# A change to a kernel

A Trainium2 kernel in raw Bass. Each change is traced through the code before it is run; then its result is given, and at the end why.

## The inputs

From the reference program:

~~~python
D_MODEL = 1024
BATCH = 1
SEQ = 1024
DEPTH = 1
DEC_BATCH = 8
DEC_SEQ = 16
PAST_LEN = 1024
CHUNK = 64
A_PAST_CHUNKS = 8
A_BAND = A_PAST_CHUNKS + 1
A_REACH = A_PAST_CHUNKS * CHUNK
N_HEADS_A = 8
HEAD_DIM_A = 64
WIDTH_A = N_HEADS_A * HEAD_DIM_A
REL_CLIP = 128
N_HEADS_B = 4
HEAD_DIM_B = 128
WIDTH_B = N_HEADS_B * HEAD_DIM_B
CONV_W = 4
B_CONV_DIM = 3 * WIDTH_B
N_HEADS_X = 4
HEAD_DIM_X = D_MODEL // N_HEADS_X
N_MEM = 256
D_FF = 2816
EPS = 1e-6
OFF_A = 0
OFF_B = OFF_A + 3 * WIDTH_A
OFF_Z = OFF_B + B_CONV_DIM
OFF_BETA = OFF_Z + WIDTH_B
OFF_DECAY = OFF_BETA + N_HEADS_B
OFF_GATE = OFF_DECAY + N_HEADS_B
N_IN = OFF_GATE + 2 * D_MODEL
kernel_name = 'hybrid_stream_band_attn_gated_delta_step'
~~~

The reference program's inputs, by name, type and shape:

~~~text
x_prompt: float32 [1, 1024, 1024]
x_sample: float32 [8, 16, 1024]
cache_a_k: float32 [1, 8, 512, 8, 64]
cache_a_v: float32 [1, 8, 512, 8, 64]
state_b_conv: float32 [1, 8, 3, 1536]
state_b_s: float32 [1, 8, 4, 128, 128]
cache_mem_k: float32 [1, 8, 256, 4, 256]
cache_mem_v: float32 [1, 8, 256, 4, 256]
mem_prompt: float32 [1, 256, 1024]
ffn1_norm: float32 [1, 1024]
ffn1_w_gate: float32 [1, 1024, 2816]
ffn1_w_up: float32 [1, 1024, 2816]
ffn1_w_down: float32 [1, 2816, 1024]
mix_norm: float32 [1, 1024]
w_in: float32 [1, 1024, 5640]
a_rel_bias: float32 [1, 8, 257]
b_conv_w: float32 [1, 4, 1536]
b_a_log: float32 [1, 4]
b_dt_bias: float32 [1, 4]
b_out_norm: float32 [1, 128]
w_branch_a: float32 [1, 512, 1024]
w_branch_b: float32 [1, 512, 1024]
w_mix_out: float32 [1, 1024, 1024]
xattn_norm: float32 [1, 1024]
mem_norm: float32 [1, 1024]
xattn_wq: float32 [1, 1024, 1024]
xattn_wk: float32 [1, 1024, 1024]
xattn_wv: float32 [1, 1024, 1024]
xattn_wo: float32 [1, 1024, 1024]
ffn2_norm: float32 [1, 1024]
ffn2_w_gate: float32 [1, 1024, 2816]
ffn2_w_up: float32 [1, 1024, 2816]
ffn2_w_down: float32 [1, 2816, 1024]
final_norm: float32 [1024]
~~~

## The kernel

This version passes the check below. Parts that the changes do not touch are left out, as marked.

~~~python
from contextlib import ExitStack
import numpy as np
import concourse.bass as bass
from concourse import mybir
F32 = mybir.dt.float32
F32R = mybir.dt.float32r
ALU = mybir.AluOpType
ACT = mybir.ActivationFunctionType
AX_X = mybir.AxisListType.X
P = 128
D = 1024
KD = D // P
SEQ = 1024
DB, DS = 8, 16
T = SEQ + DB * DS
NT_TILES = T // P
THIRD = T // 3
FF = 2816
NFF = FF // P
# ... lines 20 to 30 left out
NPS = 4
class Counter:
    def __init__(self, nc, ctx, name):
        self.sem = ctx.enter_context(nc.semaphore(name))
        self.base = 0
        self.at_stage = []
    def at(self, k):
        return self.base + k
# ... lines 39 to 42 left out
def last_use(j, turn):
    same = sharing(j, turn)
    at = same.index(j)
    return (0, same[at - 1]) if at else (1, same[-1])
def load_units(sp, k, first, turns, turn, at_turn=None, then=None):
# ... lines 48 to 60 left out
    if turns > 1:
        with sp.Fori(1, turns) as i:
# ... lines 63 to 67 left out
    for j in range(k.ahead):
        users = sharing(j, turn) or [turn - 1]
        sp.wait_ge(k.unit_split.sem, k.unit_split.at(turn * (turns - 1) + users[-1] + 1))
        sp.dma_start(k.w_raw[j][:, :], k.units[first + turns * turn + j]).then_inc(k.raw_landed[j].sem, 16)
def units_ahead(k):
    return min(RING, k.turn_sizes[k.phase + 1]) if k.phase + 1 < len(k.turn_sizes) else 0
def split_units(pool, k, turns, jobs, first=None, left=None):
    turn = len(jobs)
    first = first or jobs
    def one(i, j):
        s, same = slot(j, turn), sharing(j, turn)
        back, last = last_use(j, turn)
        if not (isinstance(i, int) and i < back):
            used = first if isinstance(i, int) else jobs
            pool.wait_ge(k.dense_done.sem, k.dense_done.at(jobs[-1] * i + (used[last] - jobs[-1] * back)))
        elif left:
            pool.wait_ge(k.dense_done.sem, k.dense_done.at(left[s]))
        pool.wait_ge(k.raw_landed[s].sem, k.raw_landed[s].at(16 * len(same) * i + 16 * (same.index(j) + 1)))
        pool.tensor_tensor(k.w_hi[s][:, :], k.w_raw[s][:, :], k.zero[:, 0:1].to_broadcast([P, D]), ALU.add)\
            .then_inc(k.unit_hi.sem, 1)
        pool.wait_ge(k.unit_hi.sem, k.unit_hi.at(turn * i + (j + 1)))
        pool.tensor_tensor(k.w_lo[s][:, :], k.w_raw[s][:, :], k.w_hi[s][:, :].bitcast(F32),
                           ALU.subtract).then_inc(k.unit_split.sem, 1)
    for j in range(turn):
        if j or not k.split_ahead:
            one(0, j)
    if turns > 1:
        with pool.Fori(1, turns) as i:
            for j in range(turn):
                one(i, j)
    k.split_ahead = units_ahead(k) > 0
    if k.split_ahead:
        users = sharing(0, turn)
        pool.wait_ge(k.dense_done.sem, k.dense_done.at(jobs[-1] * (turns - 1) + jobs[users[-1]]))
        pool.wait_ge(k.raw_landed[0].sem, k.raw_landed[0].at(16 * len(users) * turns + 16))
        pool.tensor_tensor(k.w_hi[0][:, :], k.w_raw[0][:, :], k.zero[:, 0:1].to_broadcast([P, D]), ALU.add)\
            .then_inc(k.unit_hi.sem, 1)
        pool.wait_ge(k.unit_hi.sem, k.unit_hi.at(turns * turn + 1))
        pool.tensor_tensor(k.w_lo[0][:, :], k.w_raw[0][:, :], k.w_hi[0][:, :].bitcast(F32),
                           ALU.subtract).then_inc(k.unit_split.sem, 1)
def product(pe, out, tiles, n0, n1, between=None):
    last = len(tiles) - 1
    for part in range(3):
        if part == 1 and between:
            between()
        for i, (wh, wl, xh, xl) in enumerate(tiles):
            mm = pe.matmul(out, wl if part == 2 else wh, (xl if part == 1 else xh)[:, n0:n1],
                           start=(part == 0 and i == 0), stop=(part == 2 and i == last))
    return mm
def units_done(k, turns, turn):
    for u in range(turn):
        k.raw_landed[slot(u, turn)].base += 16 * turns
    for sig in (k.unit_hi, k.unit_split):
        sig.base += turns * turn
    k.next_unit += turns * turn
    k.phase += 1
class Stage:
    def __init__(self, k, sync, gpsimd, tensor, scalar, vector):
        self.k, self.number, self.phase, self.first_unit = k, len(k.stages), k.phase, k.next_unit
        self.sync, self.gpsimd, self.tensor, self.scalar, self.vector = sync, gpsimd, tensor, scalar, vector
        for c in k.counters:
            c.at_stage.append(c.base)
        k.stages.append(self)
    def enter(self):
        k = self.k
        for c in k.counters:
            c.base = c.at_stage[self.number]
        k.phase, k.next_unit = self.phase, self.first_unit
        k.ahead = min(RING, k.turn_sizes[self.phase]) if 0 < self.phase < len(k.turn_sizes) else 0
        k.split_ahead = self.phase > 1
        return self
def run_stages(nc, *stages):
    with nc.Block() as block:
        @block.sync
        def _(sp):
            for s in stages:
                s.enter().sync(sp)
        @block.gpsimd
        def _(pool):
            for s in stages:
                s.enter().gpsimd(pool)
        @block.tensor
        def _(pe):
            for s in stages:
                s.enter().tensor(pe)
        @block.scalar
        def _(act):
            for s in stages:
                s.enter().scalar(act)
        @block.vector
        def _(dve):
            for s in stages:
                s.enter().vector(dve)
class Filler:
    PIECES = 3 * KD
    def __init__(self, main, units, plan, ahead=0):
        self.main, self.units, self.plan, self.ahead = main, units, plan, ahead
        self.count = 3 * units
        assert sum(plan) == self.count * self.PIECES, sum(plan)
    def jobs(self):
        return tuple(3 * (u + 1) for u in range(self.main + self.units))
    def products(self, k, pe, i, place, xh, xl):
        turn, per_turn = self.main + self.units, 3 * (self.main + self.units)
        first = sum(self.plan[:place])
        for m in range(first, first + self.plan[place]):
            g, r = 3 * self.main + m // self.PIECES, m % self.PIECES
            u, n, part, c = g // 3, g % 3, r // KD, r % KD
            if r == 0:
                if n == 0:
                    pe.wait_ge(k.unit_split.sem, k.unit_split.at(turn * i + (turn * self.ahead + u + 1)))
                pe.wait_ge(k.evacuated.sem, k.evacuated.at(per_turn * i + (per_turn * self.ahead + g + 1)))
            w = (k.w_lo if part == 2 else k.w_hi)[slot(u, turn)]
            mm = pe.matmul(k.ps[g % 2][:, 0:THIRD], w[:, c * P:(c + 1) * P],
                           (xl if part == 1 else xh)[:, c, n * THIRD:(n + 1) * THIRD], start=(r == 0),
                           stop=(r == self.PIECES - 1))
            if r == self.PIECES - 1:
                mm.then_inc(k.dense_done.sem, 1)
    def finished(self, place, places=1):
        a = sum(self.plan[:place])
        b = sum(self.plan[:place + places])
        return [3 * self.main + g for g in range(self.count) if a < (g + 1) * self.PIECES <= b]
def ffn_phase(nc, k, name, norm, x, xh, xl, work, tail, bias_rows=None, memory=None):
    turns = NFF // 2
    h_hi = nc.alloc_sbuf_tensor_at(name + "_h_hi", [P, 2, T], F32R, offset=work)
    h_lo = nc.alloc_sbuf_tensor_at(name + "_h_lo", [P, 2, T], F32R, offset=work + 8 * T)
    gate = nc.alloc_sbuf_tensor_at(name + "_gate", [P, 3, THIRD], F32, offset=work + 16 * T)
# ... lines 194 to 208 stand in the diff
        def turn(i):
            order = order_of(i)
            for g, (u, n) in enumerate(order):
                if n == 0:
                    pe.wait_ge(k.unit_split.sem, k.unit_split.at(6 * i + (u + 1)))
                if order is by_third and u == 0:
                    norm.wait_split(pe, n)
                if memory and isinstance(i, int) and i == 0:
                    memory.bank_free(pe, g)
                if g < NPS:
                    pe.wait_ge(k.x_added.sem, k.x_added.at(24 * i + (g + 1)))
# ... lines 220 to 226 stand in the diff
                          xh[:, c, :], xl[:, c, :]) for c in range(KD)]
                mm = product(pe, k.ps[g % NPS][:, 0:THIRD], tiles, n * THIRD, (n + 1) * THIRD,
                             (lambda: norm.total(pe, 2)) if order is by_third and g == 2 else None)
                mm.then_inc(k.dense_done.sem, 1)
                if order is by_third and g == 1:
                    norm.sums(pe, 2)
                if memory and isinstance(i, int) and i == 0 and g == 0:
                    memory.turn_last(pe)
            g = 12
            pe.wait_ge(k.unit_split.sem, k.unit_split.at(6 * i + 6))
            for n in range(3):
                pe.wait_ge(k.h_ready.sem, k.h_ready.at(6 * i + (3 + n + 1)))
                for d in range(KD):
                    if g >= 12 + NPS:
                        pe.wait_ge(k.x_added.sem, k.x_added.at(24 * i + (g - 12 + 1)))
                    elif g == 12:
                        pe.wait_ge(k.gate_ready.sem, k.gate_ready.at(6 * i + 6))
                    else:
                        pe.wait_ge(k.gate_used.sem, k.gate_used.at(6 * i + (g - 13 + 4 + 3)))
                    tiles = [(k.w_hi[1 + c][:, d * P:(d + 1) * P], k.w_lo[1 + c][:, d * P:(d + 1) * P],
                              h_hi[:, c, :], h_lo[:, c, :]) for c in range(2)]
                    mm = product(pe, k.ps[g % NPS][:, 0:THIRD], tiles, n * THIRD, (n + 1) * THIRD)
                    mm.then_inc(k.dense_done.sem, 1)
                    g += 1
                    if isinstance(i, int) and i == LAST and n >= 1 and d == 4:
                        tail.sums(pe, n - 1)
                    if isinstance(i, int) and i == LAST and n >= 1 and d == 5:
                        tail.total(pe, n - 1)
        if memory:
            memory.norm_split(pe)
        turn(0)
        with pe.Fori(1, LAST) as i:
            turn(i)
        turn(LAST)
# ... lines 261 to 273 stand in the diff
            memory.norm_split(act)
        if bias_rows:
            bias_rows.load(act)
        if norm:
            norm.square(act, 2)
            norm.gather(act, 2)
            norm.root(act, 2)
            norm.upper(act, 2)
        if bias_rows:
            act.wait_ge(k.unit_split.sem, k.unit_split.at(3))
            bias_rows.store(act)
        turn(0)
        with act.Fori(1, turns) as i:
            turn(i)
        if bias_rows:
            bias_rows.stored(act)
        if memory:
            memory.stored(act)
        act.preload_act_table_set("natural_log_exp_and_others")
        third_added(0)
        tail.square(act, 0)
        tail.gather(act, 0)
        tail.root(act, 0)
        third_added(1)
        tail.square(act, 1)
        if tail.out is None:
            tail.upper(act, 0)
        tail.gather(act, 1)
        tail.root(act, 1)
    def vector(dve):
        def turn(i):
            at = {un: g for g, un in enumerate(order_of(i))}
            for c in range(2):
                for n in range(3):
                    g = at[2 * c + 1, n]
# ... lines 309 to 315 stand in the diff
                        .then_inc(k.gate_used.sem, 1)
                    dve.wait_ge(k.hid_made.sem, k.hid_made.at(6 * i + (j + 1)))
                    dve.wait_ge(k.gate_used.sem, k.gate_used.at(6 * i + (j + 1 + 3)))
                    dve.tensor_tensor(h_lo[:, c, cols], hid[:, j % 2, :], h_hi[:, c, cols].bitcast(F32),
                                      ALU.subtract).then_inc(k.h_ready.sem, 1)
            g = 12
            for n in range(3):
                for d in range(KD):
                    dve.wait_ge(k.dense_done.sem, k.dense_done.at(JOBS * i + (g + 1)))
                    xs = x[:, d, n * THIRD:(n + 1) * THIRD]
                    dve.scalar_tensor_tensor(out=xs, in0=k.ps[g % NPS][:, 0:THIRD], scalar=0.5, in1=xs,
                                             op0=ALU.mult, op1=ALU.add).then_inc(k.x_added.sem, 1)
                    g += 1
                    if isinstance(i, int) and i == LAST and 12 + 13 < g <= 12 + 21:
                        tail.scale_chunk(dve, 0, g - 26)
                        if g == 33 and tail.out is None:
                            tail.lower_both(dve, 0)
        if norm:
            norm.scale(dve, 2)
            norm.lower_both(dve, 2)
        if bias_rows:
            bias_rows.spread(dve)
        turn(0)
        with dve.Fori(1, LAST) as i:
            turn(i)
        turn(LAST)
    stage = Stage(k, sync, gpsimd, tensor, scalar, vector)
    units_done(k, turns, 6)
    if norm:
        norm.done()
    k.dense_done.base += JOBS * turns
    k.x_added.base += 24 * turns
    for sig in (k.gate_used, k.gate_ready, k.hid_made, k.h_ready):
        sig.base += 6 * turns
    return stage
class NormSignals:
    def __init__(self, k, name):
        self.nsq, self.ntotal = k.counter(name + "_squared"), k.counter(name + "_total")
        self.nparts, self.ngathered = k.counter(name + "_parts"), k.counter(name + "_gathered")
        self.nln, self.nrinv = k.counter(name + "_ln"), k.counter(name + "_rinv")
        self.nscaled, self.nhi = k.counter(name + "_scaled"), k.counter(name + "_upper")
        self.nsplit = [k.counter(f"{name}_lower{h}") for h in range(2)]
        self.nout = [k.counter(f"{name}_stored{b}") for b in range(2)]
class Norm:
    def __init__(self, nc, k, signals, name, x, gains, hi, lo, work, width, cols, squares_at,
                 rinv_at=None, out=None):
        self.k, self.s, self.x, self.gains, self.hi, self.lo, self.out = k, signals, x, gains, hi, lo, out
        self.nb, self.width = width // cols, cols
        self.tmp = nc.alloc_sbuf_tensor_at(name + "_tmp", [P, 2, KD, cols], F32, offset=work)
        self.rinv = nc.alloc_sbuf_tensor_at(name + "_rinv", [P, 2, cols], F32,
                                            offset=work + 8 * KD * cols if rinv_at is None else rinv_at)
        self.squares = nc.alloc_sbuf_tensor_at(name + "_squares", [P, KD, width], F32, offset=squares_at)
    def cols(self, n):
        return slice(n * self.width, (n + 1) * self.width)
    def square(self, act, n):
        s = self.s
        for h in range(2):
            c = slice(4 * h, 4 * h + 4)
            act.activation(self.squares[:, c, self.cols(n)], self.x[:, c, self.cols(n)], ACT.Square)\
                .then_inc(s.nsq.sem, 1)
    def sums(self, pe, n):
        k, s = self.k, self.s
        for c in range(KD):
            if c % 4 == 0:
                pe.wait_ge(s.nsq.sem, s.nsq.at(2 * n + c // 4 + 1))
            r = 32 * (c % 4)
            mm = pe.matmul(k.ps[4 + n][r:r + 32, 0:self.width], k.ones[:, 0:32], self.squares[:, c, self.cols(n)],
                           start=(c < 4), stop=(c >= 4), tile_position=(0, r))
        mm.then_inc(s.nparts.sem, 1)
    def total(self, pe, n):
        k, s = self.k, self.s
        pe.wait_ge(s.ngathered.sem, s.ngathered.at(n + 1))
        pe.matmul(k.ps[4 + n][:, 0:self.width], k.ones[:, :], self.rinv[:, n % 2, :], start=True, stop=True)\
            .then_inc(s.ntotal.sem, 1)
    def gather(self, act, n):
        k, s = self.k, self.s
        act.wait_ge(s.nparts.sem, s.nparts.at(n + 1))
        if n >= 2:
            act.wait_ge(s.nscaled.sem, s.nscaled.at(2 * (n - 1)))
        act.activation(self.rinv[:, n % 2, :], k.ps[4 + n][:, 0:self.width], ACT.Copy).then_inc(s.ngathered.sem, 1)
# ... lines 396 to 472 left out
def last_norm_phase(nc, k, norm):
# ... lines 474 to 484 left out
    def scalar(act):
        act.wait_ge(k.x_added.sem, k.x_added.at(NPS))
# ... lines 487 to 495 left out
class Core:
    def __init__(self, nc, ctx):
# ... lines 498 to 500 left out
        at = (nc.sbuf_base + 63) // 64 * 64
# ... lines 502 to 514 left out
        self.ps = [self.psum[:, b, :] for b in range(8)]
        self.raw_landed = [self.counter(f"raw_landed{s}") for s in range(RING)]
        self.unit_hi, self.unit_split = self.counter("unit_hi"), self.counter("unit_split")
        self.dense_done, self.evacuated = self.counter("dense_done"), self.counter("evacuated", 2)
        self.gate_ready, self.gate_used = self.counter("gate_ready"), self.counter("gate_used", 3)
        self.hid_made, self.h_ready = self.counter("hid_made"), self.counter("h_ready")
        self.x_added = self.counter("x_added", NPS)
# ... lines 522 to 625 left out
def attention_phase(nc, k, norm, decay, xh, xl, x, x_to, work):
    at = [work]
# ... lines 628 to 633 left out
    at[0] = work + 4 * KD * T
# ... lines 635 to 651 left out
    STEPS, SAMPLE, FULL = len(TILES), TILES.index(None), 4
# ... lines 653 to 666 left out
    def sync(sp):
        decay.load(sp)
        def store_x():
            sp.wait_ge(k.x_added.sem, k.x_added.at(NPS))
# ... lines 671 to 673 left out
    def gpsimd(pool):
        split_units(pool, k, PAIRS, filler.jobs(), (7, 8) + filler.jobs()[2:], (0, 0, 0))
    def tensor(pe):
# ... lines 677 to 753 left out
        def job(i, g, u, n, between=None):
# ... lines 755 to 759 left out
            product(pe, k.ps[g % ND][:, 0:THIRD], tiles, n * THIRD, (n + 1) * THIRD, between)\
                .then_inc(k.dense_done.sem, 1)
        def first_jobs():
            for n in range(3):
                norm.wait_split(pe, n)
                if n == 1:
                    pe.wait_ge(k.x_added.sem, k.x_added.at(NPS))
# ... lines 767 to 804 left out
    def scalar(act):
        def evacuate(i, g):
            act.wait_ge(k.dense_done.sem, k.dense_done.at(DONE * i + (g + 1)))
# ... lines 808 to 846 left out
        def take(i, g, u, n):
            act.wait_ge(k.dense_done.sem, k.dense_done.at(DONE * i + (g + 1)))
# ... lines 849 to 924 left out
        act.wait_ge(k.x_added.sem, k.x_added.at(NPS))
# ... lines 926 to 1061 left out
    for s_, n in ((k.dense_done, DONE), (k.evacuated, DONE), (k.v_turned, 2), (k.vn_ready, 2), (k.scored, STEPS),
# ... lines 1063 to 1085 left out
        at = [SBUF_END - 4 * (NM * P + DB) - 3 * 4 * KD * 8 - 32 * 3 - 736 - 3 * 160]
# ... lines 1087 to 1204 left out
def delta_phase(nc, k, decay, xh, xl, work):
    at = [work]
# ... lines 1207 to 1262 left out
    def gpsimd(pool):
        split_units(pool, k, HB, (3, 6, 9, 12))
# ... lines 1265 to 1415 left out
    def scalar(act):
        def evacuate(i, place):
            evacuate_these(i, filler.finished(place))
        def evacuate_these(i, products):
            for g in products:
                act.wait_ge(k.dense_done.sem, k.dense_done.at(12 * i + (g + 1)))
# ... lines 1422 to 1427 left out
        def silu_row(c, n, landed):
            act.wait_ge(k.pad_landed[c].sem, k.pad_landed[c].at(landed))
            act.activation(pad[:, c, :], pad[:, c, :], ACT.Silu).then_inc(k.silued.sem, 1)
# ... lines 1431 to 1449 left out
        def turn(i, final):
# ... lines 1451 to 1494 left out
            act.activation(z[:, :], z[:, :], ACT.Silu).then_inc(k.silued.sem, 1)
# ... lines 1496 to 1680 left out
    for sig, n in ((k.evacuated, 12), (k.dense_done, 12), (k.squared, 9), (k.lned, 9), (k.sq_summed, 9), (k.rooted, 9),
# ... lines 1682 to 1714 left out
def memory_phase(nc, k, own_norm, norm, xh, xl, work, end):
# ... lines 1716 to 1726 left out
    def gpsimd(pool):
        for j in range(UNITS):
            s = slot(j, UNITS)
            pool.wait_ge(k.unit_hi.sem, k.unit_hi.at(j + 1))
            if j >= RING:
                pool.wait_ge(k.dense_done.sem, k.dense_done.at(last_use(j, UNITS)[1] + 1))
            pool.tensor_tensor(k.w_lo[s][:, :], k.w_raw[s][:, :], k.w_hi[s][:, :].bitcast(F32), ALU.subtract)\
                .then_inc(k.unit_split.sem, 1)
    def tensor(pe):
# ... lines 1736 to 1744 left out
        for j in range(UNITS):
# ... lines 1746 to 1750 left out
            product(pe, k.ps[j % 2][:, 0:NMEM], tiles, 0, NMEM).then_inc(k.dense_done.sem, 1)
# ... lines 1752 to 1755 left out
    def scalar(act):
        def unit_upper(j):
            s = slot(j, UNITS)
            act.wait_ge(k.raw_landed[s].sem, k.raw_landed[s].at(16 * (sharing(j, UNITS).index(j) + 1)))
            if j >= RING:
                act.wait_ge(k.dense_done.sem, k.dense_done.at(last_use(j, UNITS)[1] + 1))
# ... lines 1762 to 1766 left out
        for j in range(UNITS + 1):
            if j + 2 < UNITS:
                unit_upper(j + 2)
            if j < UNITS:
                act.wait_ge(k.dense_done.sem, k.dense_done.at(j + 1))
# ... lines 1772 to 1793 left out
    for sig in (k.dense_done, k.evacuated, k.turned, k.pt_ready):
# ... lines 1795 to 1825 left out
def merge_phase(nc, k, sources, yh, yl, hi, lo, work, stage):
# ... lines 1827 to 1832 left out
    JOBS = len(order)
# ... lines 1834 to 1839 left out
    def gpsimd(pool):
        split_units(pool, k, 1, used_after(order, 2))
    def tensor(pe):
        for j, (m, n) in enumerate(order):
# ... lines 1844 to 1847 left out
            for ab in range(2):
# ... lines 1849 to 1852 left out
                product(pe, k.ps[2 * (j % 2) + ab][:, 0:THIRD], tiles, n * THIRD, (n + 1) * THIRD)\
                    .then_inc(k.dense_done.sem, 1)
    def scalar(act):
# ... lines 1856 to 1869 left out
        for j in range(JOBS):
            if j == RING:
                third_upper(act, k, st, yh, 2)
            if j + 1 < JOBS:
# ... lines 1874 to 1876 left out
            if j + 2 < JOBS:
                load(j + 2)
    def vector(dve):
        third_lower(dve, k, st, yh, yl, 0)
        third_lower(dve, k, st, yh, yl, 1)
        for j in range(JOBS):
            if j == RING:
                third_lower(dve, k, st, yh, yl, 2)
            dve.wait_ge(k.dense_done.sem, k.dense_done.at(2 * j + 2))
# ... lines 1886 to 1899 left out
    k.dense_done.base += 2 * JOBS
    for sig in (k.merged, k.gated, k.gate_sigmoid, k.merged_hi, k.merged_split):
        sig.base += JOBS
    for b in range(2):
        k.kv_slot[b].base += 16 * JOBS
    return stage
def residual_phase(nc, k, x, xh, xl, tail, sources=None, work=None, x_from=None):
# ... lines 1907 to 1918 left out
    def gpsimd(pool):
        split_units(pool, k, 1, used_after(order, 1))
    def tensor(pe):
        for j, (m, n) in enumerate(order):
# ... lines 1923 to 1930 left out
            product(pe, k.ps[j % NPS][:, 0:THIRD], tiles, n * THIRD, (n + 1) * THIRD,
                    (lambda: tail.total(pe, SUMMED[j - 1])) if j - 1 in SUMMED else None).then_inc(k.dense_done.sem, 1)
            if j in SUMMED:
                tail.sums(pe, SUMMED[j])
    def scalar(act):
# ... lines 1936 to 1945 left out
        for n in range(2):
            act.wait_ge(k.x_added.sem, k.x_added.at(NPS + 3 * BACK + RING * (n + 1)))
# ... lines 1948 to 1951 left out
        act.wait_ge(k.x_added.sem, k.x_added.at(NPS + 3 * KD))
    def vector(dve):
# ... lines 1954 to 1956 left out
        for j, (m, n) in enumerate(order):
            if sources and j == RING:
                third_lower(dve, k, st, xh, xl, 2)
            dve.wait_ge(k.dense_done.sem, k.dense_done.at(j + 1))
# ... lines 1961 to 1963 left out
            dve.tensor_tensor(xs, xs, k.ps[j % NPS][:, 0:THIRD], ALU.add).then_inc(k.x_added.sem, 1)
# ... lines 1965 to 1975 left out
    for sig in (k.dense_done, k.x_added):
        sig.base += len(order)
    return stage
def cross_phase(nc, k, norm, xh, xl, room1, room2):
    at = {1: room1, 2: room2}
# ... lines 1981 to 2000 left out
    def gpsimd(pool):
        split_units(pool, k, HX, (5, 6), None, (-1, 0, -2))
    def tensor(pe):
# ... lines 2004 to 2049 left out
        for g in range(6):
# ... lines 2051 to 2059 left out
            product(pe, k.ps[g % 2][:, 0:THIRD], tiles, n * THIRD, (n + 1) * THIRD,
                    (lambda: norm.total(pe, 2)) if g == 2 else None).then_inc(k.dense_done.sem, 1)
# ... lines 2062 to 2086 left out
    def scalar(act):
        def evacuate(i, g, ahead):
            u, n = (g // 3, g % 3) if ahead else (g % 2, g // 2)
            act.wait_ge(k.dense_done.sem, k.dense_done.at(6 * i + (6 * ahead + g + 1)))
# ... lines 2091 to 2211 left out
    for sig, n in ((k.dense_done, 6), (k.evacuated, 6), (k.scored, STEPS), (k.maxed, STEPS), (k.score_read, STEPS),
# ... lines 2213 to 2375 left out
~~~

## The check

Each version is built for the chip and then run in the instruction-level simulator with its race detector on. The run must end, and the outputs must be finite and agree with the reference within bounds. A version can fail by a data race, a semaphore race, a deadlock, NaN or inf, wrong values, a read of memory that it has not written, or a refusal by the build. The simulator fills memory that was never written with NaN and refuses most reads of bytes that still belong to an earlier tile.

## Change 1, to the kernel above

~~~diff
--- before.py
+++ after.py
@@ -194,15 +194,17 @@
     hid = nc.alloc_sbuf_tensor_at(name + "_hid", [P, 2, THIRD], F32, offset=work + 20 * T)
     JOBS = 36
     by_unit = [(u, n) for u in range(4) for n in range(3)]
-    by_third = [(u, n) for n in range(3) for u in range(2)] + by_unit[6:]
+    by_third = [(u, n) for n in range(3) for u in range(3)] + by_unit[9:]
     LAST = turns - 1
     def order_of(i):
         return by_third if norm and isinstance(i, int) and i == 0 else by_unit
+    def gates_of(i):
+        return [(u // 2, n) for u, n in order_of(i) if u % 2 == 0]
     def sync(sp):
         load_units(sp, k, k.next_unit, turns, 6)
     def gpsimd(pool):
         if norm:
-            split_units(pool, k, turns, (3, 6, 9, 12, 36, 36), (5, 6, 9, 12, 36, 36), (-1, 0, -2))
+            split_units(pool, k, turns, (3, 6, 9, 12, 36, 36), (7, 8, 9, 12, 36, 36), (-1, 0, -2))
         else:
             split_units(pool, k, turns, (3, 6, 9, 12, 36, 36), None, (-3, 0, -1))
     def tensor(pe):
@@ -220,7 +222,7 @@
                 else:
                     u0, n0 = order[g - NPS]
                     if u0 % 2 == 0:
-                        pe.wait_ge(k.gate_ready.sem, k.gate_ready.at(6 * i + (u0 // 2 * 3 + n0 + 1)))
+                        pe.wait_ge(k.gate_ready.sem, k.gate_ready.at(6 * i + (gates_of(i).index((u0 // 2, n0)) + 1)))
                     else:
                         pe.wait_ge(k.gate_used.sem, k.gate_used.at(6 * i + (u0 // 2 * 3 + n0 + 1 + 3)))
                 tiles = [(k.w_hi[u % RING][:, c * P:(c + 1) * P], k.w_lo[u % RING][:, c * P:(c + 1) * P],
@@ -261,13 +263,11 @@
     def scalar(act):
         def turn(i):
             at = {un: g for g, un in enumerate(order_of(i))}
-            for c in range(2):
-                for n in range(3):
-                    g = at[2 * c, n]
-                    act.wait_ge(k.dense_done.sem, k.dense_done.at(JOBS * i + (g + 1)))
-                    act.wait_ge(k.gate_used.sem, k.gate_used.at(6 * i + (3 * c + n + 1)))
-                    act.activation(gate[:, n, :], k.ps[g % NPS][:, 0:THIRD], ACT.Silu)\
-                        .then_inc(k.gate_ready.sem, 1)
+            for c, n in gates_of(i):
+                g = at[2 * c, n]
+                act.wait_ge(k.dense_done.sem, k.dense_done.at(JOBS * i + (g + 1)))
+                act.wait_ge(k.gate_used.sem, k.gate_used.at(6 * i + (3 * c + n + 1)))
+                act.activation(gate[:, n, :], k.ps[g % NPS][:, 0:THIRD], ACT.Silu).then_inc(k.gate_ready.sem, 1)
         def third_added(n):
             act.wait_ge(k.x_added.sem, k.x_added.at(24 * LAST + NPS + 8 * (n + 1)))
         if memory:
@@ -309,7 +309,7 @@
                     j = 3 * c + n
                     cols = slice(n * THIRD, (n + 1) * THIRD)
                     dve.wait_ge(k.dense_done.sem, k.dense_done.at(JOBS * i + (g + 1)))
-                    dve.wait_ge(k.gate_ready.sem, k.gate_ready.at(6 * i + (j + 1)))
+                    dve.wait_ge(k.gate_ready.sem, k.gate_ready.at(6 * i + (gates_of(i).index((c, n)) + 1)))
                     up = k.ps[g % NPS][:, 0:THIRD]
                     dve.tensor_tensor(hid[:, j % 2, :], up, gate[:, n, :], ALU.mult).then_inc(k.hid_made.sem, 1)
                     dve.tensor_tensor(h_hi[:, c, cols], up, gate[:, n, :], ALU.mult)\
~~~

### Trace

1. The hunks in order.
   - (a) `by_third` becomes three units per third followed by `by_unit[9:]`.
   - (b) `gates_of(i)` is new: the even units of `order_of(i)` as (c, n).
   - (c) The `first` tuple of the norm branch's `split_units` goes from (5, 6, ...) to (7, 8, ...).
   - (d) PE's bank-free wait on `gate_ready` uses an index into `gates_of`.
   - (e) ACT's Silu loop runs in `gates_of` order. It touches `gate`, PSUM banks 0 to 3, `gate_ready` and `gate_used`.
   - (f) DVE's wait on `gate_ready` uses the same index.
   - No tensor, shape, operand or instruction count changes.

2. Order of turn 0 with `norm`: g0 (0,0), g1 (1,0), g2 (2,0), g3 (0,1), g4 (1,1), g5 (2,1), g6 (0,2), g7 (1,2), g8 (2,2), g9 (3,0), g10 (3,1), g11 (3,2). `by_unit[9:]` starts at unit 3, so all twelve jobs appear once. `gates_of(0)` is (0,0), (1,0), (0,1), (1,1), (0,2), (1,2), giving `gate_ready` values 1 to 6. For every other turn the order is `by_unit`, and the index equals 3c+n, the old number. A loop variable of `Fori` fails `isinstance(i, int)`, so those turns and turn 10 (LAST) are numerically unchanged. The same holds for turn 0 without `norm`.

3. Are weight slots overwritten too early? The down product reads `k.w_hi[1 + c]` for units 4 and 5, and the up products use `u % RING`. Together with three-entry `left` tuples this fits a ring of three: unit 3 takes slot 0, unit 4 slot 1, unit 5 slot 2. Pool's wait for unit 3 is on `used[0]` = 7. Unit 0 last runs at g6, whose completion makes `dense_done` 7. Unit 4 waits for 8, and unit 1 ends at g7. Unit 5 waits for 9, and unit 2 ends at g8. These are exact. The old 5 and 6 would have been too early, so hunk (c) is needed and matches. In turn 1, slot 0 waits at 36 + 12 − 36 = 12, the completion of g11, which is still unit 3's last use.

4. Does PE see each unit split before use? The wait stands at `n == 0`: g0 for 1, g1 for 2, g2 for 3, g9 for 4. In each case the unit's first job has n = 0, and later jobs follow in PE program order. The new point is g2 waiting for `unit_split` 3 before `norm.total(pe, 2)`. Could that close a cycle? Pool's first three splits wait on `left` values of −1, 0 and −2, which concern the earlier phase's products, and on raw landings. `load_units` issues the first `k.ahead` raw loads at the end of the preceding phase on `unit_split` alone. Pool reaches its wait for 7 only after unit 2. No wait there needs the norm of this phase, so `unit_split` 3 arrives independently.

5. Norm hooks. `norm.wait_split(pe, n)` fires at `u == 0`, now g0, g3, g6. Each is the first job of its third, so units 1 and 2 of a third come after the wait, and unit 3 comes after all three. `norm.sums(pe, 2)` stays after g1 and `norm.total(pe, 2)` inside g2. Previously the wait for third 1 preceded `total`; is it needed there? `total` waits for `s.ngathered.at(n + 1)` = 3, and the `gather` behind it waits for `nparts` 3 and, for n = 2, `nscaled` 2. Those waits cover `rinv[:, 0, :]` and bank 6 directly. g2 itself reads only third 0. ACT performs square, gather, root and upper of third 2 before its first Silu. PE reaches `total` at g2, and its first dependence on a gate is at g4, so no cycle forms there. Bank 6 is disjoint from banks 0 to 3.

6. The single `gate[:, n, :]` buffer per third is now written for c = 1 much sooner. Can it overwrite the c = 0 value before DVE reads it? `gate_used` is created with 3, which agrees with DVE waiting for j+1+3 after its own increment. ACT's second Silu, (1,0), waits for `gate_used` 4, which is DVE j = 0's second multiply. The first multiply, also reading `gate`, precedes it, and the Trainium skill states that VectorE's queue is strict FIFO. (1,1) waits for 5 (j = 1) and (1,2) for 6 (j = 2). The c = 0 gates wait for 1, 2, 3, already met. The overwrite is ordered.

7. Does DVE read the right gate? It keeps j order.
   - j = 0: g1, `gate_ready` 1.
   - j = 1: g4, value 3.
   - j = 2: g7, value 5.
   - j = 3: g9, value 2. That is Silu (1,0), and it still sits in `gate[:, 0, :]`, since the next write there is turn 1's and waits for `gate_used` 7, made by j = 3.
   - j = 4: g10, value 4.
   - j = 5: g11, value 6.

   Every wait names the Silu whose result is read. `hid`, `h_hi` and `h_lo` keep their sequence.

8. PSUM banks, g % 4. The skill warns that two engines in one bank and quadrant raise a collision, so each reuse needs its reader's completion.
   - g4, bank 0: (0,0), `gate_ready` 1.
   - g5, bank 1: (1,0), `gate_used` 4.
   - g6, bank 2: (2,0), `gate_ready` 2. The old formula would have said 4, so the new index is exact.
   - g7, bank 3: (0,1), value 3.
   - g8, bank 0: (1,1), `gate_used` 5.
   - g9, bank 1: (2,1), `gate_ready` 4.
   - g10, bank 2: (0,2), value 5.
   - g11, bank 3: (1,2), `gate_used` 6.
   - g12, bank 0: held (2,2), and the unchanged wait for `gate_ready` 6 is that Silu.
   - g13, g14, g15: `gate_used` 7, 8, 9, the readers of g9, g10, g11.

   All close.

9. Deadlock walk. g0 to g3 need only splits, norm and `x_added` 1 to 4, with 4 primed. Silu 1 follows g0, DVE j = 0 follows g1, Silu 2 follows g2 and `gate_used` 4. So g4, g5 and g6 can run. g3 gives Silu 3, g4 gives j = 1, g5 gives Silu 4, and g7 to g9 become free. g6 gives Silu 5, g7 gives j = 2, g8 gives Silu 6, and g10 and g11 become free. Pool's wait for 7 is met after g6, before PE's g9 needs unit 3. Its waits for 8 and 9 precede the down product's `unit_split` 6. No engine waits for a later step of its own dependents.

10. Side hooks. `memory.bank_free(pe, g)` and the `bias_rows` bodies are left out. ACT's wait for `unit_split` 3 before `bias_rows.store` rests on Pool only (step 4). Whether a phase has both `memory` and `norm` is not printed; without `norm` nothing moves. Scratch overlays of the norm: the first gate write has the same guards as before, and the second now needs DVE j = 0, which follows `norm.lower_both(dve, 2)` on DVE. DVE's `h_hi` writes also stay after it.

11. Semaphores: within the phase `gate_ready` still has only ACT as incrementer and `gate_used` only DVE, six per turn, so the phase-end bases agree.

12. Weighing: no fault was found. The riskiest new access is ACT's early write of `gate[:, 0, :]` for (1,0), closed by `act.wait_ge(k.gate_used.sem, k.gate_used.at(6 * i + (3 * c + n + 1)))` at 4. The remaining doubt lies in the left-out hooks. The forecast is a pass.

Verdict before the run: it passes the check (chance of passing: 93 in 100).

### Result

The version passed the check.

## Why change 1 passed

A near version deadlocked:

~~~text
DeadlockException: Deadlock detected!
simulate(): machine quiescent with 40 timeline(s) still parked — deadlock:
  core 0 I-14122: parked on SemWait { wait: SyncWait { sync_type: semaphore, id: 105, ant_name: Some("dense_done"), wait_mode: sem_ge_imm, wait_value: Some(671), wait_reg: None }, receive_overhead_ns: 8 }
  core 0 I-15028: parked on SemWait { wait: SyncWait { sync_type: semaphore, id: 107, ant_name: Some("gate_ready"), wait_mode: sem_ge_imm, wait_value: Some(70), wait_reg: None }, receive_overhead_ns: 29 }
~~~

From that version to this one:

~~~diff
--- before.py
+++ after.py
@@ -199,4 +199,6 @@
     def order_of(i):
         return by_third if norm and isinstance(i, int) and i == 0 else by_unit
+    def gates_of(i):
+        return [(u // 2, n) for u, n in order_of(i) if u % 2 == 0]
     def sync(sp):
         load_units(sp, k, k.next_unit, turns, 6)
@@ -221,5 +223,5 @@
                     u0, n0 = order[g - NPS]
                     if u0 % 2 == 0:
-                        pe.wait_ge(k.gate_ready.sem, k.gate_ready.at(6 * i + (u0 // 2 * 3 + n0 + 1)))
+                        pe.wait_ge(k.gate_ready.sem, k.gate_ready.at(6 * i + (gates_of(i).index((u0 // 2, n0)) + 1)))
                     else:
                         pe.wait_ge(k.gate_used.sem, k.gate_used.at(6 * i + (u0 // 2 * 3 + n0 + 1 + 3)))
@@ -262,11 +264,9 @@
         def turn(i):
             at = {un: g for g, un in enumerate(order_of(i))}
-            for c in range(2):
-                for n in range(3):
-                    g = at[2 * c, n]
-                    act.wait_ge(k.dense_done.sem, k.dense_done.at(JOBS * i + (g + 1)))
-                    act.wait_ge(k.gate_used.sem, k.gate_used.at(6 * i + (3 * c + n + 1)))
-                    act.activation(gate[:, n, :], k.ps[g % NPS][:, 0:THIRD], ACT.Silu)\
-                        .then_inc(k.gate_ready.sem, 1)
+            for c, n in gates_of(i):
+                g = at[2 * c, n]
+                act.wait_ge(k.dense_done.sem, k.dense_done.at(JOBS * i + (g + 1)))
+                act.wait_ge(k.gate_used.sem, k.gate_used.at(6 * i + (3 * c + n + 1)))
+                act.activation(gate[:, n, :], k.ps[g % NPS][:, 0:THIRD], ACT.Silu).then_inc(k.gate_ready.sem, 1)
         def third_added(n):
             act.wait_ge(k.x_added.sem, k.x_added.at(24 * LAST + NPS + 8 * (n + 1)))
@@ -310,5 +310,5 @@
                     cols = slice(n * THIRD, (n + 1) * THIRD)
                     dve.wait_ge(k.dense_done.sem, k.dense_done.at(JOBS * i + (g + 1)))
-                    dve.wait_ge(k.gate_ready.sem, k.gate_ready.at(6 * i + (j + 1)))
+                    dve.wait_ge(k.gate_ready.sem, k.gate_ready.at(6 * i + (gates_of(i).index((c, n)) + 1)))
                     up = k.ps[g % NPS][:, 0:THIRD]
                     dve.tensor_tensor(hid[:, j % 2, :], up, gate[:, n, :], ALU.mult).then_inc(k.hid_made.sem, 1)
~~~

The place that could most easily have broken is turn 0 of the norm branch, now in the order g0 (0,0), g1 (1,0), g2 (2,0), g3 (0,1), up to g8 (2,2), then unit 3. Bank 2 still holds (2,0) when PE comes to g6, so ACT must have read it by then. `for c, n in gates_of(i)` gives the Silus PE's order, and PE's `gates_of(i).index((u0 // 2, n0)) + 1` makes that wait 2, the number of that Silu.

The near version kept ACT's c-major order: g0, g3, g6, then g2. After two Silus ACT waited for `dense_done` 7, which g6 makes, while PE's old formula waited before g6 for `gate_ready` 3 + 0 + 1 = 4. The message fits: `gate_ready` 70 is 66 + 4, 66 being six per turn over one earlier eleven-turn phase, and `dense_done` 671 then implies a base of 664. It names semaphores, not engines. I-15028 is PE's, since DVE would still be held at `dense_done` 8, by g7. Pool's wait for unit 3 is also for `dense_done` 7, so I-14122 is ACT's or Pool's; by the code both stand at that value.

The deciding rule comes from the code: two in-order streams must not each wait for a count that the other raises only later. The kernel before the change was safe because its `by_third` ran units 0 and 1 through all thirds before unit 2.

The trace in hindsight. The forecast was right. Steps 8 and 9 decided it: g6 waits for `gate_ready` 2, where "The old formula would have said 4", and the walk then runs to g11. Recounted, those values hold.

Step 4 has false words: "Pool's first three splits wait on `left` values". `if j or not k.split_ahead` skips unit 0 in a phase with `split_ahead`, as the earlier phases implied by the message's bases make this one; only two waits remain, 0 and −2. The conclusion stands. Step 1's "No tensor, shape, operand or instruction count changes" holds for counts only: in turn 0 the bank operands move, as (0,1) goes from bank 2 to bank 3, and step 8 counts the new banks.

The ring of three in step 3 rests on left-out lines, as do the hooks in step 10. The pass settles those doubts for the simulator; a chip is not run.

To carry over. When a change reorders jobs over rotating PSUM banks, list the order in which each consuming engine takes them, and check that no consumer waits for a job that is itself held by a bank the consumer frees only later.
